# A change to a kernel

A Trainium2 kernel in raw Bass. Each change is traced through the code before it is run; then its result is given, and at the end why.

## The inputs

From the reference program:

~~~python
D_MODEL = 1024
BATCH = 1
SEQ = 512
DEPTH = 2
N_A = DEPTH // 2
N_B = DEPTH - N_A
POOL_WINDOWS = (2, 4, 8, 16)
POOL_GROUP = D_MODEL // len(POOL_WINDOWS)
N_HEADS = 16
HEAD_DIM = 64
N_KV_GROUPS = 4
HEADS_PER_GROUP = N_HEADS // N_KV_GROUPS
CMP_STRIDE = 16
CMP_LEN = 2 * CMP_STRIDE
CMP_HIDDEN = 128
SLC_BLOCK = 64
N_SELECT = 16
WINDOW = 512
Q_BLOCK = 64
N_BRANCH = 3
ROPE_THETA = 500000.0
ROT_DIM = HEAD_DIM // 4
D_FF = 2816
CONV_W = 3
PLE_DIM = 256
EPS = 1e-6
NEG = -1e30
FORCE_SCORE = 1e4
N_Q_HEADS = 8
N_KV_HEADS = 2
GROUP = N_Q_HEADS // N_KV_HEADS
WINDOW_2 = 128
ATTN_BLOCK = WINDOW_2
Q_WIDTH = N_Q_HEADS * HEAD_DIM
KV_WIDTH = N_KV_HEADS * HEAD_DIM
NUM_BUCKETS = 32
MAX_DISTANCE = 128
CONV_CHANNELS = D_MODEL // 2
CONV_WIDTH = 31
EVEN_IN = Q_WIDTH + 2 * KV_WIDTH + 2 * CONV_CHANNELS
EVEN_CAT = Q_WIDTH + CONV_CHANNELS
LRU_WIDTH = D_MODEL
LRU_HEADS = 8
LRU_BLOCK = LRU_WIDTH // LRU_HEADS
LRU_CONV_WIDTH = 4
RG_LRU_C = 8.0
RMS_EPS = 1e-6
LN_EPS = 1e-5
def setup_inputs(seed=0):
    out = dict(first_inputs(seed))
    for name, value in second_inputs(seed + 1).items():
        if name != "x":
            out[name + "_2"] = value
    return out
def setup_inputs(seed=0):
    import zlib
    import numpy as np
    out = dict(_drawn_inputs(seed))
    spreads = {}
    factors = {'norm_kv': 4.431,
     'cmp_pos_k': 8.0,
     'ffn_conv_b': 2.669,
     'norm_ple': 5.079,
     'norm_ffn1_2': 4.685,
     'norm_mix_2': 3.375,
     'norm_ffn2_2': 5.568,
     'attn_sinks_2': 27.675,
     'conv_ln_g_2': 22.066,
     'conv_ln_b_2': 22.727,
     'gate_a_b_2': 47.764,
     'gate_x_b_2': 31.503,
     'norm_final_2': 22.041,
     'conv_b_b_2': 8.0,
     'lru_conv_b_2': 4.387,
     'rel_bias_2': 3.17}
    for name, (base, spread) in spreads.items():
        noise = np.random.default_rng([zlib.crc32(name.encode()), seed]).standard_normal(out[name].shape)
        drawn = base * np.exp(spread * noise) if base else spread * noise
        out[name] = jnp.asarray(drawn.astype(out[name].dtype))
    for name, factor in factors.items():
        out[name] = (out[name] * factor).astype(out[name].dtype)
    return out
~~~

## The kernel

This version passes the check below. Parts that the changes do not touch are left out, as marked.

~~~python
from contextlib import ExitStack
import concourse.bass as bass
import numpy as np
from concourse import mybir
F32 = mybir.dt.float32
F32R = mybir.dt.float32r
BF16 = mybir.dt.bfloat16
I32 = mybir.dt.int32
ALU = mybir.AluOpType
ACT = mybir.ActivationFunctionType
AX = mybir.AxisListType.X
P = 128
T = 512
# ... lines 14 to 19 left out
SLOT = 16
# ... lines 21 to 24 left out
QK_SCALE = HD ** -0.5
# ... lines 26 to 28 left out
CS = 16
NCMP = T // CS - 1
NC = 32
TAPS = 31
PAD = 3
CC = 4
# ... lines 35 to 41 left out
VEC_LIST = [
# ... lines 43 to 46 left out
    ("cb_w", TAPS * CC), ("cb_b", 4), ("ln_g", 4), ("ln_b", 4), ("lru_w", 32), ("lru_b", 8), ("ga_b", 8),
# ... lines 48 to 93 left out
        STAGE_ORDER.append("attn")
    if _name == "ple1":
        STAGE_ORDER.append("final1")
STAGE_ORDER.append("final2")
NEXT_PREP = {"pool": "up0", "down0": "ple0", "ple0": "kv", "wout0": "up1", "down1": "ple1", "ple1": "final1",
             "final1": "up2", "down2": "mixe", "wout1": "up3", "down3": "up4", "down4": "mixo", "wout2": "up5",
             "down5": "final2"}
BAND = P + CS
EARLY = 4
FINAL_ONE = {0: range(0, 2), 1: range(2, 5), NF - 2: range(5, ND)}
HALF_POOL = SLOT * P // 2
ROPE_FREE = [FREE0["kproj"] + 5 + _r for _r in range(4)] + [None] + [FREE0["qproj"] + 1 + _r for _r in range(8)]
ROT_HALF = HD // 8
def rot_count(r):
    return 4 * 16 * len([k for k in range(r % 2, r + 1, 2) if k != 4])
CS_SHIFTED, CS_DONE = NT + 1 + 2, 2 * NT + 1 + 5 + 1
T_ORDER = (0, 2, 3, 1)
USES = ((0,), (1,), (2, 3))
SLOTS = 4
CS_BANKS = (2, 3, 4, 7)
FLIP_BANKS = (1, 2, 7, 3)
ACC_BANKS = {1: 5, 2: 6}
Q_BANKS = (0, 1, 6)
E_UNITS = 8
E_SPANS = (4 * P, 3 * P)
PE_TAPS = 19
TAPS_EACH, LN_AT = 7, (4, 6)
SCORE_AT = ((0, 0, P), (0, P, 2 * P), (1, 0, 2 * P), (1, 2 * P, 2 * P))
UNITS = 2 * NH
FIRST_TAPS, EIN_TAPS = 8, {1: 5, 2: 8, 3: 8, 4: 8, 5: 7}
TAP_STEPS = [(1, _t) for _t in range(FIRST_TAPS)]
# ... lines 125 to 131 stand in the diff
LAM_STEPS = 18
def use_span(x):
    return sum(NT - kb for kb in USES[x]) * P
def use_at(x, kb):
    return sum(NT - k for k in USES[x] if k < kb) * P
def unit(u):
    s, b = u // 2, u % 2
    return s, b, 2 * (s // 8) + s % 2
def x_before(prep):
    return ND * PREP_OF[prep]
def pairs(eng, n, body, peel=0):
    if n > 2:
        for i in range(peel):
            body(i)
        with eng.Fori(peel, n - 1) as i:
            body(i)
        body(n - 1)
    else:
        for i in range(n):
            body(i)
def build(nc, a, stop_after=None):
    with ExitStack() as ctx:
        def sb(name, shape, dt=F32, to=ctx):
            return to.enter_context(nc.sbuf_tensor(name, shape, dt))
        def sem(name):
            return ctx.enter_context(nc.semaphore(name))
        x = sb("x", [P, ND, T])
        with ExitStack() as part:
            probs = [sb(f"probs{i}", [P, 10 * P], to=part) for i in range(3)]
            pc_hi = sb("pc_hi", [P, NG, T], F32R, to=part)
            pc_lo = sb("pc_lo", [P, NG, T], F32R, to=part)
# ... lines 163 to 241 left out
        with ExitStack() as part:
# ... lines 243 to 257 left out
            glu = sb("glu", [P, CC, TAPS - 1 + T], to=part)
            cy = sb("cy", [P, CC, T], to=part)
            tap_diag = sb("tap_diag", [P, PE_TAPS, P], to=part)
# ... lines 261 to 323 left out
        glu_sig, glu_done, y_seed, y_tap, y_tap_first, y_made = (
            sem(n) for n in ("glu_sig", "glu_done", "y_seed", "y_tap", "y_tap_first", "y_made"))
        y_part = sem("y_part")
        part_of_tap = [tap_parts[:, i] for i in range(6)]
# ... lines 328 to 330 left out
        ln_mm, ln_vec, ln_sq, ln_act, ln_hi, ln_lo = (
            sem(n) for n in ("ln_mm", "ln_vec", "ln_sq", "ln_act", "ln_hi", "ln_lo"))
# ... lines 333 to 350 left out
        def col(name, m):
            at = VC[name] + m
            return vec[:, at:at + 1] if isinstance(at, int) else vec[:, bass.ds(at, 1)]
# ... lines 354 to 437 left out
        def _(pe):
# ... lines 439 to 550 left out
            def turn_rs(count):
                pe.wait_ge(rs_done, count)
# ... lines 553 to 763 left out
            def even():
# ... lines 765 to 811 left out
                    elif x == 0:
                        pe.wait_ge(v_kept, 2)
                    else:
                        pe.wait_ge(y_tap, MOVED_AT[1])
                    for kb in (2 * x, 2 * x + 1):
                        for t in range(kb, min(kb + 2, NT)):
                            to, at = (kb % 2 * 2 + t - kb) * P, P if t == kb else 0
                            mm = pe.transpose(bank[4 + x][:, to:to + P], eprobs[u % 3][:, t, at:at + P], ident[:])
                    mm.then_inc(turned, 1)
                def pv(u, x):
                    r, half = u // 2, u % 2
                    if half == 0 and x == 0:
                        if r:
                            pe.wait_ge(o_lo_done, ND + r)
                        else:
                            pe.wait_ge(y_tap, MOVED_AT[2])
                    pe.wait_ge(kept_a, 2 * u + x + 1)
                    for kb in (2 * x, 2 * x + 1):
                        n, at = min(2, NT - kb) * P, x * 4 * P + kb % 2 * 2 * P
                        mm = pe.matmul(bank[6][:, kb * P:kb * P + n], vz[:, half, kb], eturned[u % 3][:, at:at + n],
                                       start=half == 0 and kb == 0, stop=half == 1 and kb == NT - 1, skip_group_check=True)
                    mm.then_inc(pv_done, 1)
                def taps(first, last):
                    for tap in range(first, min(last, PE_TAPS)):
                        if tap == 0:
                            pe.wait_ge(taps_made, 1)
                            pe.wait_ge(glu_zero, 1)
                            pe.wait_ge(glu_done, CC)
                        mm = pe.matmul(bank[MISC][:], tap_diag[:, tap], glu[:, CC - 1, tap:tap + T], start=tap == 0,
                                       stop=tap == PE_TAPS - 1)
                        if tap == PE_TAPS - 1:
# ... lines 843 to 849 stand in the diff
                    for c in range(CC):
                        if i:
                            pe.wait_ge(ln_sq, c + 1)
                        mm = pe.matmul(bank[LN][:], ones[:], (cy[:, c], squares_of[c])[i], start=c == 0, stop=c == CC - 1)
                    mm.then_inc(ln_mm, 1)
                def output(chunks, ks, end=False):
                    j = J0["wout1"]
                    for n in chunks:
                        pe.wait_ge(w_lo_done, j + 1 + n // 2)
                        pe.wait_ge(exp_done, 5 * (E_UNITS - 1 + n // 2))
                        for k in ks:
                            if k >= CC:
                                pe.wait_ge(ln_lo, k - CC + 1)
                            else:
                                pe.wait_ge(o_lo_done, ND + k + 1)
                            mm = three(bank[n][:], *tile_of((j + n // 2) % 2, n % 2 * ND + k), e_hi[:, k], e_lo[:, k],
                                       k == 0, k == CC - 1)
                        if end:
                            mm.then_inc(seg_done, 1)
                made = 0
                for u in range(E_UNITS + 1):
                    if u < E_UNITS:
                        for t in range(NT):
                            qk(u, t)
                    if u == 0:
                        turn_values()
                    for x in range(2):
                        if u >= 2:
                            turn(u - 2, x)
                        if u >= 3:
                            pv(u - 3, x)
                        count = TAPS_EACH // 2 + x * (TAPS_EACH % 2)
                        taps(made, made + count)
                        made += count
                    if u in LN_AT:
                        layer_sums(LN_AT.index(u))
# ... lines 886 to 894 left out
                output((0, 1), (6, 7, 3), end=True)
                output((2, 3), (4, 5, 6, 7, 3), end=True)
# ... lines 897 to 965 left out
        def _(act):
            def split_w(j, count=None, segs=None):
                if j >= n_jobs:
                    return
                act.wait_ge(w_loaded[j % 2], 16 * (j // 2 + 1) if count is None else count)
# ... lines 971 to 973 left out
                act.activation(w_hi[j % 2][:, 0:n], w_raw[j % 2][:, 0:n], ACT.Copy).then_inc(w_hi_done, 1)
            def wait_apart(s, count):
                act.wait_ge(s, count)
                if not isinstance(count, int):
                    act.wait_ge(const_set, 3)
            def root(prep):
                n = PREP_OF[prep]
                act.wait_ge(stat_done, n + 1)
                act.activation(rs[:], bank[STAT][:], ACT.Sqrt, bias=eps[:, 0:1], scale=1.0 / D).then_inc(root_done, 1)
            def final_root():
                n = PREP_OF["final2"]
                act.wait_ge(stat_done, n + 1)
                act.activation(rs[:, 0:NT], bank[STAT][:, 0:NT], ACT.Sqrt, bias=eps[:, 0:1], scale=1.0 / D).then_inc(root_done, 1)
# ... lines 987 to 990 left out
            def hi_of_x(prep, m):
                act.activation(h_hi[:, m], x[:, m], ACT.Copy, scale=col(GAIN[prep], m)).then_inc(h_hi_done, 1)
# ... lines 993 to 1006 left out
            def conv_up(l):
# ... lines 1008 to 1011 left out
                def body(i):
                    for u in range(2):
# ... lines 1014 to 1021 left out
                        for g in (1, 0):
                            wait_apart(acc_free, FREE0[stage] + 2 * f + 2)
                            act.activation(bank[CONV_A + g][:], taps_in[:, g, PAD:], ACT.Identity,
                                           bias=col(f"conv{l}_b", g * NF + f), scale=col(f"conv{l}_2", g * NF + f))\
# ... lines 1026 to 1029 left out
                        act.activation(act_hi[:, f], hid[:, u], ACT.Copy).then_inc(act_hi_done, 1)
                pairs(act, NF // 2, body, peel=1 - l)
            def glu_up(n):
                stage = f"up{n}"
                n0, j0, s0 = n * NF, J0[stage], SEG0[stage]
                def body(i):
                    for u in range(2):
# ... lines 1037 to 1049 left out
                        act.activation(act_hi[:, f], hid[:, u], ACT.Copy).then_inc(act_hi_done, 1)
# ... lines 1051 to 1064 left out
            def squares_of_both(m):
# ... lines 1066 to 1069 left out
                act.activation(silu_g[:], x[:, m], ACT.Square, scale=col("final1", m)).then_inc(sq_done, 1)
            def hi_of_two(m):
                if m == 0:
                    act.wait_ge(fold_set, 3)
                act.activation(input_of(2, m)[0], x[:, m], ACT.Copy, scale=gain_two[:, m:m + 1]).then_inc(h_hi_done, 1)
            def roots_of_both():
                n = PREP_OF["final1"]
                act.wait_ge(stat_done, n + 1)
                act.activation(rs[:], bank[STAT][:], ACT.Sqrt, bias=eps_two[:, 0:1], scale=1.0 / D).then_inc(root_done, 1)
                act.wait_ge(stat_done, n + 2)
                act.activation(rs_one[:], bank[CONV_A][:], ACT.Sqrt, bias=eps[:, 0:1], scale=1.0 / D).then_inc(root_done, 1)
            def ple(l):
# ... lines 1082 to 1084 left out
                for k in range(2):
                    act.activation(p_hi[:, k], taps_in[:, k, PAD:], ACT.Copy).then_inc(p_hi_done, 1)
# ... lines 1087 to 1089 left out
                for m in range(ND):
# ... lines 1091 to 1098 left out
                    if l == 0:
                        act.wait_ge(x_ready, x_before(nxt) + m + 1)
                        act.activation(h2_hi[:, m], x[:, m], ACT.Copy, scale=col("kv", m)).then_inc(h2_hi_done, 1)
# ... lines 1102 to 1111 left out
            def start():
# ... lines 1113 to 1121 left out
                act.activation(t_sum[:, 1], t_sum[:, 0], ACT.Sqrt, bias=eps[:, 0:1], scale=1.0 / D).then_inc(tok_root, 1)
                act.wait_ge(tok_inv, 1)
                act.wait_ge(band_loaded, 16)
                act.activation(band_rs[:, 3], band[:, 1], ACT.Copy, scale=t_sum[:, 2, 3:4]).then_inc(band_a, 1)
                act.wait_ge(w_loaded[0], 16)
                act.activation(w_hi[0][:, 0:HALF_POOL], w_raw[0][:, 0:HALF_POOL], ACT.Copy).then_inc(half_hi_done, 1)
            def pool():
                def average_hi(m):
                    act.wait_ge(pool_u_done, m + 1)
                    act.activation(h_hi[:, m], bank[4 + m % 4][:], ACT.Copy, scale=col("mix0", m)).then_inc(pool_hi_done, 1)
# ... lines 1132 to 1138 left out
                act.activation(w_hi[0][:, HALF_POOL:], w_raw[0][:, HALF_POOL:], ACT.Copy).then_inc(w_hi_done, 1)
# ... lines 1140 to 1151 left out
            def attention_inputs():
# ... lines 1153 to 1157 left out
                for m in range(ND):
                    act.activation(h_hi[:, m], x[:, m], ACT.Copy, scale=col("mix1", m)).then_inc(h_hi_done, 1)
                for j in range(J0["kproj"] + 2, J0["qproj"]):
                    split_w(j)
                def key_his(r):
                    act.wait_ge(roped, r + 1)
                    for half in range(2):
                        src, g = slice(half * HD, (half + 1) * HD), 2 * (r % 2) + half
                        for to in (src, slice((1 - half) * HD, (2 - half) * HD)):
                            act.activation(kst[to, r // 2, g, 0], kT[src, r], ACT.Copy).then_inc(k_hi_done, 1)
                act.wait_ge(rs_col_done, 1)
                for t in range(NT):
                    act.wait_ge(seg_done, SEG0["vproj"] + t + 2)
                    act.activation(vst[:, t, :, :, 0:HD], bank[t][:].rearrange("p (b g d) -> p b g d", b=2, g=NG), ACT.Copy,
                                   scale=rs_col[:, t:t + 1]).then_inc(v_hi_done, 1)
# ... lines 1173 to 1181 left out
                act.activation(cpos_b[:], bank[STAT][:, NG * NC::256], ACT.Copy).then_inc(cmp_act, 1)
# ... lines 1183 to 1192 left out
                def query_his(c):
# ... lines 1194 to 1196 left out
                    for half in range(2):
                        rows = slice(half * HD, (half + 1) * HD)
                        act.activation(oq[rows, 2 * c + half], query_of[c][rows], ACT.Copy).then_inc(q_hi_done, 1)
# ... lines 1200 to 1208 left out
            def attention():
# ... lines 1210 to 1218 left out
                def keep_hi(u, x):
# ... lines 1220 to 1224 left out
                    act.activation(w_hi[spare][:, at:at + span], bank[4 + n % 2][:, 0:span], ACT.Copy).then_inc(u_hi, 1)
                def keep_half(s):
# ... lines 1227 to 1229 left out
                    act.activation(e4[0:HD, s % 2], bank[6 + s % 2][HD:P], ACT.Copy).then_inc(half_kept, 1)
                def out_hi(c):
                    act.wait_ge(o_sum, 2 * c + 2)
                    act.activation(o_hi[:, c], o_f[c % 2][:], ACT.Copy).then_inc(o_hi_done, 1)
                def compressed_hi(t):
                    act.wait_ge(cs_turned, t + 1)
                    act.activation(pc_hi[:, :, t * P:(t + 1) * P],
                                   bank[4 + t][:].rearrange("p (g q) -> p g q", g=NG), ACT.Copy).then_inc(cs_hi, 1)
                act.wait_ge(vc_zero, 1)
                act.wait_ge(cmp_vec, 3)
                for r in range(4):
# ... lines 1241 to 1243 left out
                    act.activation(to, src, ACT.Copy).then_inc(vc_hi_done, 1)
# ... lines 1245 to 1279 left out
            def even():
                def first_products(start, end):
                    for tap in range(start, end):
                        if tap == 0:
                            act.wait_ge(glu_zero, 1)
                        if tap >= 6:
                            act.wait_ge(y_tap_first, tap - 5)
                        act.activation(part_of_tap[tap % 6], glu[:, 0, tap:tap + T], ACT.Copy, scale=col("cb_w", tap * CC))\
                            .then_inc(y_part, 1)
                for c in range(6):
# ... lines 1290 to 1292 left out
                    if c < 4:
# ... lines 1294 to 1296 left out
                        to = bank[ACC_BANKS[c]][:] if c in ACC_BANKS else cy[:, c]
                        act.activation(to, glu[:, c, TAPS - 1:], ACT.Identity, bias=col("cb_b", c),
                                       scale=col("cb_w", (TAPS - 1) * CC + c)).then_inc(y_seed, 1)
                    if c >= 1:
                        first_products(6 * (c - 1), 6 * c)
                act.activation(ident_r[:], ident[:], ACT.Copy).then_inc(ident_kept, 1)
                for i in range(4):
                    act.wait_ge(flipped, i + 1)
                    act.activation(eb_hi[:, 2 * i:2 * i + 2].rearrange("p h s -> p (h s)"), bank[FLIP_BANKS[i]][:], ACT.Copy,
                                   scale=1.0 / QK_SCALE).then_inc(bias_hi, 1)
                split_w(J0["wout1"])
                act.wait_ge(zeroed, 2)
                act.wait_ge(v_turned, 1)
                for half in range(2):
                    cols = slice(half * HD, (half + 1) * HD)
                    act.activation(vz[:, half, :, cols], bank[4][:].rearrange("p (t q) -> p t q", t=NT)[:, :, cols], ACT.Copy)\
                        .then_inc(v_kept, 1)
                def exps(u):
                    st = estat[:, u % 2]
                    act.wait_ge(nmax_done, u + 1)
                    if u == 0:
                        act.wait_ge(y_tap_first, TAPS - 1)
                    if u >= 3:
                        act.wait_ge(turned, 2 * (u - 2))
                    for t in range(NT):
                        n = P if t == 0 else 2 * P
                        act.activation(eprobs[u % 3][:, t, 2 * P - n:], score_of(u, t), ACT.Exp, bias=st[:, 1, t:t + 1],
                                       scale=QK_SCALE, accum_out=st[:, 2, t:t + 1]).then_inc(exp_done, 1)
                    act.activation(st[:, 0], st[:, 1], ACT.Exp, bias=sinks[:, u:u + 1]).then_inc(exp_done, 1)
                def keep(u, x):
                    act.wait_ge(turned, 2 * u + x + 1)
                    if u >= 3:
                        act.wait_ge(pv_done, 2 * (u - 3) + x + 1)
                    at, n = x * 4 * P, E_SPANS[x]
                    act.activation(eturned[u % 3][:, at:at + n], bank[4 + x][:, 0:n], ACT.Copy).then_inc(kept_a, 1)
                def silu_of(c):
                    act.wait_ge(ln_vec, CC + 2 + c)
                    act.activation(cy[:, c], cy[:, c], ACT.Silu, bias=col("ln_b", c), scale=col("ln_g", c)).then_inc(ln_act, 1)
# ... lines 1335 to 1342 stand in the diff
                        out_hi((u - 5) // 2)
                    if u >= 2:
# ... lines 1345 to 1350 stand in the diff
                            act.activation(squares_of[c], cy[:, c], ACT.Square).then_inc(ln_sq, 1)
                    if u == LN_AT[1]:
                        split_w(J0["wout1"] + 1)
                act.wait_ge(ln_mm, 2)
                act.activation(rs[:], bank[LN][:], ACT.Sqrt, bias=eps[:, 1:2], scale=1.0 / (CC * P)).then_inc(ln_act, 1)
                keep(6, 0)
                keep(6, 1)
                out_hi(2)
                keep(7, 0)
                keep(7, 1)
                for c in range(CC):
                    silu_of(c)
                    cast_of(c)
                out_hi(3)
            def lam_exp():
                act.wait_ge(lam_vec, 1)
                act.activation(lt[:, 1], lt[:, 0], ACT.Exp, scale=-1.0).then_inc(lam_act, 1)
            def odd():
                def split_gate_weights(g):
                    j = J0["lgate"] + g
                    act.wait_ge(w_loaded[j % 2], 16 * (j // 2 + 1))
                    act.activation(lg_hi[g][:], w_raw[j % 2][:, 0:ND * P], ACT.Copy).then_inc(w_hi_done, 1)
                def seed(c):
                    act.wait_ge(acc_free, FREE0["rec"] + c + 1)
                    act.activation(rc[:, c], taps_in[:, c % 2, PAD:], ACT.Identity, bias=col("lru_b", c),
                                   scale=col("lru_w", 3 * ND + c)).then_inc(r_seed, 1)
                def hi_of_rec(c):
                    act.wait_ge(r_tap, 3 * c + 3)
                    act.activation(r_hi[:, c], rc[:, c], ACT.Copy).then_inc(rc_hi, 1)
                def gates_of(c):
                    for g, (to, bias) in enumerate(((ra, "ga_b"), (ri, "gx_b"))):
                        act.wait_ge(lgate_done, 2 * c + g + 1)
                        act.activation(to[:, c], bank[4 + (2 * c + g) % 4][:], ACT.Sigmoid, bias=col(bias, c)).then_inc(g_sig, 1)
                def exps(pair):
                    for c in pair:
# ... lines 1386 to 1388 left out
                        act.activation(expv[:, c % 4], ra[:, c], ACT.Exp, scale=sp8[:, c:c + 1]).then_inc(l_exp, 1)
                    for c in pair:
                        act.wait_ge(l_exp, c + 1)
                        act.activation(ra[:, c], ra[:, c], ACT.Tanh, scale=sp4[:, c:c + 1]).then_inc(l_tanh, 1)
# ... lines 1393 to 1401 left out
                def hi_of_y(c):
                    act.wait_ge(y_done, c + 1)
                    act.activation(r_hi[:, c], y_of[c], ACT.Copy).then_inc(y_hi, 1)
# ... lines 1405 to 1487 left out
        def _(dve):
            def split_w(j, count=None):
                if j >= n_jobs:
                    return
                dve.wait_ge(w_hi_done, j + 1 if count is None else count)
# ... lines 1493 to 1500 left out
            def split_x(prep, m):
                dve.wait_ge(h_hi_done, H_COUNT[prep] + m + 1)
                dve.scalar_tensor_tensor(out=h_lo[:, m], in0=x[:, m], scalar=col(GAIN[prep], m),
                                         in1=h_hi[:, m].bitcast(F32), op0=ALU.mult, op1=ALU.subtract).then_inc(h_lo_done, 1)
            def add_to_x(prep, m, acc, factor):
                dve.scalar_tensor_tensor(out=x[:, m], in0=acc, scalar=factor, in1=x[:, m], op0=ALU.mult,
                                         op1=ALU.add).then_inc(x_ready, 1)
# ... lines 1508 to 1527 left out
            def pool():
                def average_lo(m):
                    dve.wait_ge(pool_hi_done, m + 1)
                    dve.scalar_tensor_tensor(out=h_lo[:, m], in0=bank[4 + m % 4][:], scalar=col("mix0", m),
                                             in1=h_hi[:, m].bitcast(F32), op0=ALU.mult, op1=ALU.subtract)\
                        .then_inc(pool_lo_done, 1)
                def residual(m):
                    dve.wait_ge(x_loaded[m // (ND // 2)], 16)
                    dve.wait_ge(seg_done, m + 1)
                    add_to_x("up0", m, bank[m % 4][:], col("pool_scale", m))
# ... lines 1538 to 1561 left out
            def conv_up(l):
# ... lines 1563 to 1568 left out
                def body(i):
                    for u in range(2):
# ... lines 1571 to 1576 left out
                        for n, (tap, g) in enumerate(((1, 1), (1, 0), (0, 1), (0, 0))):
                            if tap == 1:
# ... lines 1579 to 1581 left out
                            acc, back = bank[CONV_A + g][:], 2 - tap
                            dve.scalar_tensor_tensor(out=acc, in0=taps_in[:, g, PAD - back:PAD - back + T],
                                                     scalar=col(f"conv{l}_{tap}", g * NF + f), in1=acc,
                                                     op0=ALU.mult, op1=ALU.add).then_inc(tapped, 1)
# ... lines 1586 to 1639 left out
            def final_one(chunks):
# ... lines 1641 to 1645 left out
                for m in chunks:
                    dve.wait_ge(h_hi_done, H_COUNT["up2"] + ND)
                    dve.wait_ge(h_lo_done, H_COUNT["up2"] + ND)
                    dve.scalar_tensor_tensor(out=x[:, m], in0=x[:, m], scalar=col("final1", m), in1=rs_one[:], op0=ALU.mult,
# ... lines 1650 to 1685 left out
            def key_lo(m):
                dve.wait_ge(h2_hi_done, m + 1)
                dve.scalar_tensor_tensor(out=h2_lo[:, m], in0=x[:, m], scalar=col("kv", m),
                                         in1=h2_hi[:, m].bitcast(F32), op0=ALU.mult, op1=ALU.subtract).then_inc(h2_lo_done, 1)
            def angles(part):
# ... lines 1691 to 1693 left out
                if part == 2:
# ... lines 1695 to 1697 left out
                    dve.tensor_scalar(ang[1][:], ang[0][:], col("freq", 0), None, ALU.mult).then_inc(trig_step, 1)
                if part == 3:
                    dve.wait_ge(trig_step, 3)
                    dve.tensor_scalar(ang[0][:], ang[1][:], 1.0 / TWO_PI, MAGIC, ALU.mult, ALU.add).then_inc(trig_step, 1)
                    dve.wait_ge(trig_step, 4)
                    dve.tensor_scalar(ang[0][:], ang[0][:], -MAGIC, None, ALU.add).then_inc(trig_step, 1)
                for i, c in enumerate((C1, C2, C3)):
                    if part == 4 + i // 2:
                        dve.wait_ge(trig_step, 5 + i)
                        dve.scalar_tensor_tensor(out=ang[2 if i == 2 else 1][:], in0=ang[0][:], scalar=-c, in1=ang[1][:],
                                                 op0=ALU.mult, op1=ALU.add).then_inc(trig_step, 1)
# ... lines 1709 to 1713 left out
                if part == 7:
                    dve.wait_ge(trig_step, 10)
                    dve.scalar_tensor_tensor(out=ang[3][:], in0=ang[2][:], scalar=np.pi / 2, in1=ang[0][:], op0=ALU.add,
                                             op1=ALU.add).then_inc(trig_step, 1)
# ... lines 1718 to 1727 left out
            def rope_end(r, out):
# ... lines 1729 to 1739 left out
                if r == 4:
                    for half in range(2):
                        rows = slice(half * HD, (half + 1) * HD)
                        ins = dve.tensor_tensor(out[rows, :, half, 0:NCMP], t[rows, half::2], c[rows, half::2, 0:NCMP],
                                                ALU.add)
                        if half:
                            ins.then_inc(roped, 1)
                else:
                    dve.tensor_tensor(out, t, c, ALU.add).then_inc(roped, 1)
# ... lines 1749 to 1762 left out
            def attention_inputs():
                def query_in_lo(m):
                    dve.wait_ge(h_hi_done, H_COUNT["kv"] + m + 1)
                    dve.scalar_tensor_tensor(out=h_lo[:, m], in0=x[:, m], scalar=col("mix1", m),
# ... lines 1767 to 1837 left out
            def attention():
                dve.wait_ge(gates_done, 1)
                count = 0
                def step(ins):
                    nonlocal count
                    ins.then_inc(cs_vec, 1)
                    count += 1
# ... lines 1845 to 1859 left out
                for i in range(2):
                    dve.wait_ge(cs_exp, i + 1)
                    step(dve.tensor_reduce(cstat[:, 0, 2 * i:2 * i + 2].rearrange("p t s -> p (t s)"), e[i], AX, ALU.add))
                dve.wait_ge(cs_vec, count)
                step(dve.tensor_scalar(sums, sums, 1e-30, None, ALU.max))
                dve.wait_ge(cs_vec, count)
                step(dve.reciprocal(facs, sums))
                dve.wait_ge(cs_vec, count)
                step(dve.tensor_tensor(facs, facs, gates[:, :, 0:NH], ALU.mult))
                dve.wait_ge(cs_vec, count)
                for i in range(2):
                    step(dve.tensor_tensor(e[i], e[i], f[i].unsqueeze(2).broadcast_to([P, 2 * NH, NC]), ALU.mult))
                assert count == CS_DONE + 1
# ... lines 1873 to 1920 left out
                dve.wait_ge(u_hi, n + 1)
                dve.tensor_tensor(w_lo[spare][:, at:at + span], bank[4 + n % 2][:, 0:span],
                                  w_hi[spare][:, at:at + span].bitcast(F32), ALU.subtract).then_inc(u_lo, 1)
            def add_halves(s):
                c, half = s // 2, s % 2
                if half == 0 and c >= 2:
                    dve.wait_ge(o_lo_done, c - 1)
                dve.wait_ge(half_kept, s + 1)
                dve.tensor_tensor(o_f[c % 2][half * HD:(half + 1) * HD], bank[6 + s % 2][0:HD], e4[0:HD, s % 2], ALU.add)\
                    .then_inc(o_sum, 1)
            def residual(stage):
                nxt = NEXT_PREP[stage]
                for q in range(4):
                    if (stage, q) not in (("wout1", 0), ("wout2", 0)):
                        split_w(J0[stage] + q + 1)
                    for m in (2 * q, 2 * q + 1):
                        dve.wait_ge(seg_done, SEG0[stage] + m + 1)
                        add_to_x(nxt, m, bank[m % 4][:], 1.0)
                        split_x(nxt, m)
            def final():
                n = PREP_OF["final2"]
                dve.wait_ge(root_done, n + 1)
                dve.reciprocal(rs[:, NT:2 * NT], rs[:, 0:NT]).then_inc(rs_done, 1)
                dve.wait_ge(rs_done, n + 1)
                dve.wait_ge(act_lo_done, 6 * NF)
                for t in range(NT):
                    dve.tensor_scalar(hid[:, 0, t * P:(t + 1) * P], ident[:], rs[:, NT + t:NT + t + 1], None, ALU.mult)\
                        .then_inc(fold_set, 1)
                dve.wait_ge(stat_done, n + 2)
                for m in range(ND):
                    dve.scalar_tensor_tensor(out=x[:, m], in0=x[:, m], scalar=col("final2", m), in1=bank[CONV_A][:],
# ... lines 1952 to 1970 stand in the diff
                        acc = bank[ACC_BANKS[c]][:] if held else cy[:, c]
                        out = acc if held and i < MOVED_AT[c] - 1 else cy[:, c]
                        dve.scalar_tensor_tensor(out=out, in0=glu[:, c, tap:tap + T], scalar=col("cb_w", tap * CC + c),
                                                 in1=acc, op0=ALU.mult, op1=ALU.add).then_inc(y_tap, 1)
                    tapped_now += count
                dve.memset(glu[:, :, 0:TAPS - 1], 0.0).then_inc(glu_zero, 1)
                for q in range(6):
                    split_w(J0["ein"] + q + 1)
                    if q == 0:
                        norm_factors("mixe")
                    for n in (2 * q, 2 * q + 1):
                        dve.wait_ge(seg_done, SEG0["ein"] + n + 1)
                        c = n // 2
                        to = eq[:, n - 8] if n >= 8 else hid[:, c % 2] if n % 2 == 0 else taps_in[:, c % 2, PAD:]
                        dve.tensor_tensor(to, bank[n % 4][:], rs[:], ALU.mult).then_inc(acc_free, 1)
                    if q < 4:
                        dve.wait_ge(glu_sig, q + 1)
                        dve.tensor_tensor(glu[:, q, TAPS - 1:], hid[:, q % 2], taps_in[:, q % 2, PAD:], ALU.mult)\
                            .then_inc(glu_done, 1)
                    if q == 4:
                        dve.wait_ge(e_loaded, 16 * 5)
                        dve.wait_ge(diag_mm, 1)
                        dve.tensor_tensor(diag[:], bank[MISC][0:8, 0:BLOCK_F + 1], outside[:], ALU.add).then_inc(diag_vec, 1)
                        dve.tensor_scalar(nsinks[:], sinks[:], -1.0, None, ALU.mult).then_inc(diag_vec, 1)
                    if q in EIN_TAPS:
                        conv_taps(EIN_TAPS[q])
                dve.wait_ge(zeroed, 1)
                dve.wait_ge(seg_done, SEG0["einv"] + 1)
                for half in range(2):
                    rows = slice(half * HD, (half + 1) * HD)
                    dve.tensor_tensor(kz[rows, half], bank[0][rows], rs[rows], ALU.mult).then_inc(k_kept, 1)
# ... lines 2002 to 2009 left out
                conv_taps(6)
                dve.wait_ge(seg_done, SEG0["einv"] + 2)
                dve.tensor_tensor(hid[:, 0], bank[4][:], rs[:], ALU.mult).then_inc(acc_free, 1)
                split_w(J0["wout1"])
                def maxima(u, ts):
                    st = estat[:, u % 2]
                    dve.wait_ge(qk_done, 4 * u + ts[-1] + 1)
                    for t in ts:
                        dve.tensor_reduce(st[:, 0, t:t + 1], score_of(u, t), AX, ALU.max, negate=True).then_inc(max_done, 1)
                    if NT - 1 in ts:
                        dve.wait_ge(max_done, 4 * u + 4)
                        dve.wait_ge(diag_vec, 2)
                        dve.tensor_scalar(st[:, 1], st[:, 0], QK_SCALE, nsinks[:, u:u + 1], ALU.mult, ALU.min).then_inc(nmax_done, 1)
                def factor(u):
                    st = estat[:, u % 2]
                    dve.wait_ge(exp_done, 5 * (u + 1))
                    if u >= 2:
                        dve.wait_ge(e_norm, 4 * (u - 1))
                    dve.tensor_tensor(st[:, 2], st[:, 2], st[:, 0], ALU.add).then_inc(fac_done, 1)
                    dve.wait_ge(fac_done, 2 * u + 1)
                    dve.reciprocal(st[:, 3], st[:, 2]).then_inc(fac_done, 1)
                def keep_o(r):
                    dve.wait_ge(o_hi_done, ND + r + 1)
                    dve.tensor_tensor(e_lo[:, r], bank[6][:], e_hi[:, r].bitcast(F32), ALU.subtract)\
                        .then_inc(o_lo_done, 1)
                for u in range(E_UNITS):
                    if u in (5, 7):
                        keep_o((u - 5) // 2)
                    maxima(u, (0, 1))
                    conv_taps(1)
                    maxima(u, (2, 3))
                    if u == LN_AT[0] + 1:
                        dve.wait_ge(ln_mm, 1)
# ... lines 2043 to 2049 stand in the diff
                dve.wait_ge(ln_act, 1)
                dve.reciprocal(rs[:], rs[:]).then_inc(ln_vec, 1)
                keep_o(2)
                dve.wait_ge(ln_vec, CC + 1)
                for c in range(CC):
                    dve.tensor_tensor(cy[:, c], cy[:, c], rs[:], ALU.mult).then_inc(ln_vec, 1)
                for c in range(CC):
                    dve.wait_ge(ln_hi, c + 1)
                    dve.tensor_tensor(e_lo[:, CC + c], cy[:, c], e_hi[:, CC + c].bitcast(F32), ALU.subtract).then_inc(ln_lo, 1)
                keep_o(3)
            def lam_factors():
                lam = vec[:, VC["lam"]:VC["lam"] + ND]
                count = 0
                def step(ins):
                    nonlocal count
                    ins.then_inc(lam_vec, 1)
                    count += 1
                    dve.wait_ge(lam_vec, count)
                step(dve.scalar_tensor_tensor(out=lt[:, 0], in0=lam, scalar=-1.0, in1=lam, op0=ALU.mult, op1=ALU.max))
                dve.wait_ge(lam_act, 1)
                step(dve.tensor_scalar(lt[:, 2], lt[:, 1], 2.0, None, ALU.add))
                step(dve.reciprocal(lt[:, 2], lt[:, 2]))
                step(dve.tensor_tensor(lt[:, 3], lt[:, 1], lt[:, 2], ALU.mult))
                step(dve.tensor_tensor(lt[:, 4], lt[:, 3], lt[:, 3], ALU.mult))
                step(dve.tensor_scalar(lt[:, 5], lt[:, 4], 1.0 / 17, None, ALU.mult))
                for d in (15, 13, 11, 9, 7, 5, 3):
                    step(dve.scalar_tensor_tensor(out=lt[:, 5], in0=lt[:, 5], scalar=1.0 / d, in1=lt[:, 4], op0=ALU.add,
                                                  op1=ALU.mult))
                step(dve.scalar_tensor_tensor(out=lt[:, 5], in0=lt[:, 5], scalar=1.0, in1=lt[:, 3], op0=ALU.add, op1=ALU.mult))
                step(dve.tensor_scalar(lt[:, 2], lam, -1.0, 0.0, ALU.mult, ALU.max))
                step(dve.scalar_tensor_tensor(out=lt[:, 0], in0=lt[:, 5], scalar=2.0, in1=lt[:, 2], op0=ALU.mult, op1=ALU.add))
                step(dve.tensor_scalar(sp4[:], lt[:, 0], 4.0, None, ALU.mult))
                step(dve.tensor_scalar(sp8[:], lt[:, 0], -8.0, None, ALU.mult))
                assert count == LAM_STEPS
            def odd():
# ... lines 2085 to 2094 left out
                def conv(c):
                    src = taps_in[:, c % 2]
                    dve.wait_ge(r_seed, c + 1)
                    for i, tap in enumerate((2, 1, 0)):
                        if i:
                            dve.wait_ge(r_tap, 3 * c + i)
                        dve.scalar_tensor_tensor(out=rc[:, c], in0=src[:, tap:tap + T], scalar=col("lru_w", tap * ND + c),
                                                 in1=rc[:, c], op0=ALU.mult, op1=ALU.add).then_inc(r_tap, 1)
                def scan(c):
                    dve.wait_ge(l_mul, c + 1)
                    dve.scalar_tensor_tensor(out=ri[:, c], in0=expv[:, c % 4], scalar=1.0, in1=ri[:, c], op0=ALU.add,
                                             op1=ALU.mult).then_inc(l_ri, 1)
                    dve.wait_ge(l_ri, c + 1)
                    dve.tensor_tensor_scan(rc[:, c], expv[:, c % 4], ri[:, c], 0.0, ALU.mult, ALU.add).then_inc(l_scan, 1)
# ... lines 2109 to 2204 left out
        def _(pool):
# ... lines 2206 to 2210 left out
            def add(prep, m):
# ... lines 2212 to 2219 left out
                pool.tensor_tensor(sq_sum[:], sq_sum[:], square, ALU.add).then_inc(sq_added, 1)
            def squares(prep):
                clear(prep)
                for m in range(ND):
                    add(prep, m)
            def squares_of_both():
# ... lines 2226 to 2228 left out
                for m in range(ND):
# ... lines 2230 to 2233 left out
                    pool.tensor_tensor(sq_sum[:], sq_sum[:], sq[:], ALU.add).then_inc(sq_added, 1)
                    pool.wait_ge(sq_done, done + 2 * m + 2)
                    pool.wait_ge(sq_added, added + 2 * m + 2)
                    pool.tensor_tensor(sq_sum_two, sq_sum_two, silu_g[:], ALU.add).then_inc(sq_added, 1)
# ... lines 2238 to 2245 left out
            def down(n):
                prep = NEXT_PREP[f"down{n}"]
                clear(prep)
                if prep == "final2":
                    for m in range(ND - 1):
                        add(prep, m)
                else:
                    pairs(pool, ND // 2, lambda i: [add(prep, 2 * i + u) for u in range(2)])
# ... lines 2254 to 2292 left out
                        if u >= 3:
                            pool.wait_ge(u_scaled, NT * (u - 2))
                        pool.tensor_tensor(st[:, 3], st[:, 2], gates[:, :, (1 + b) * NH + s], ALU.mult).then_inc(u_fac, 1)
                        pool.wait_ge(u_fac, u)
                        for t in T_ORDER:
                            at, n = t * (t + 1) // 2 * P, (t + 1) * P
                            e = probs[(u - 1) % 3][:, at:at + n]
                            pool.tensor_scalar(e, e, st[:, 3, t:t + 1], 1.0, ALU.mult, ALU.mult).then_inc(u_scaled, 1)
                    if u >= 9 and u % 4 == 1:
                        out_lo((u - 9) // 4)
            def out_lo(c):
                pool.wait_ge(o_hi_done, c + 1)
                pool.tensor_tensor(o_lo[:, c], o_f[c % 2][:], o_hi[:, c].bitcast(F32), ALU.subtract).then_inc(o_lo_done, 1)
            def even():
                pool.wait_ge(h_lo_done, H_COUNT["mixe"] + 1)
                pool.memset(kz[:], 0.0).then_inc(zeroed, 1)
                pool.memset(vz[:], 0.0).then_inc(zeroed, 1)
                at = VC["cb_w"] + CC - 1
                taps = vec[:, at:at + CC * (PE_TAPS - 1) + 1:CC].unsqueeze(2).broadcast_to([P, PE_TAPS, P])
                pool.tensor_tensor(tap_diag[:], ident[:].unsqueeze(1).broadcast_to([P, PE_TAPS, P]), taps, ALU.mult)\
                    .then_inc(taps_made, 1)
                pool.wait_ge(glu_zero, 1)
                pool.wait_ge(glu_done, 1)
                pool.wait_ge(y_seed, 1)
                for tap in range(TAPS - 1):
                    pool.wait_ge(y_part, tap + 1)
                    if tap:
                        pool.wait_ge(y_tap_first, tap)
                    pool.tensor_tensor(cy[:, 0], cy[:, 0], part_of_tap[tap % 6], ALU.add).then_inc(y_tap_first, 1)
                for u in range(E_UNITS):
                    pool.wait_ge(fac_done, 2 * u + 2)
# ... lines 2324 to 2329 stand in the diff
                    pool.wait_ge(rc_hi, c + 1)
                    pool.tensor_tensor(r_lo[:, c], rc[:, c], r_hi[:, c].bitcast(F32), ALU.subtract).then_inc(rc_lo, 1)
                def gated(c):
                    pool.wait_ge(g_sig, 2 * c + 2)
                    pool.tensor_tensor(ri[:, c], ri[:, c], rc[:, c], ALU.mult).then_inc(l_in, 1)
                def rooted(c):
                    pool.wait_ge(l_sqrt, c + 1)
                    pool.wait_ge(l_in, c + 1)
                    pool.tensor_tensor(ri[:, c], ri[:, c], rc[:, c], ALU.mult).then_inc(l_mul, 1)
                for c in range(4):
                    lo_of_rec(c)
                gated(0)
                gated(1)
                lo_of_rec(4)
                gated(2)
                gated(3)
                lo_of_rec(5)
                lo_of_rec(6)
                rooted(0)
                rooted(1)
                lo_of_rec(7)
                rooted(2)
                rooted(3)
                gated(4)
                gated(5)
                rooted(4)
                rooted(5)
                gated(6)
                gated(7)
                def lo_of_y(c):
                    pool.wait_ge(y_hi, c + 1)
# ... lines 2361 to 2396 left out
def pool_bands():
    since = np.arange(BAND)[None, :] - np.arange(P)[:, None]
    out = np.zeros((2, len(POOL_WINDOWS), P, BAND), np.float32)
    for g, w in enumerate(POOL_WINDOWS):
        inside = (since >= 0) & (since < w)
        count = np.minimum(np.arange(BAND) + 1, w).astype(np.float32)
        out[0, g] = inside / count[None, :] - (since == 0)
        out[1, g] = inside / np.float32(w) - (since == 0)
    return np.ascontiguousarray(out.transpose(2, 0, 1, 3))
def compression_masks():
    t = np.arange(P)[:, None, None] + P * np.arange(NT)[None, :, None]
    end = CS * np.arange(NC) + 2 * CS - 1
    seen = (end <= t) & (np.arange(NC) < NCMP)
# ... lines 2410 to 2442 left out
def layout(i):
    a = {k: np.asarray(v) for k, v in i.items()}
    cols = lambda v: np.asarray(v).reshape(-1, P).T
    parts = {
# ... lines 2447 to 2450 left out
        "final2": a["norm_final_2"], "cb_w": a["conv_b_w_2"][0], "cb_b": a["conv_b_b_2"][0], "ln_g": a["conv_ln_g_2"][0],
# ... lines 2452 to 2484 left out
    glu = np.stack([ga, gb], 1).transpose(0, 2, 1, 3, 4).reshape(4, P, SLOT * P)
    out["w_ein"] = np.concatenate([glu, jobs(heads(e[:, 0:512], E_ORDER, 1))], 0)
# ... lines 2487 to 2522 left out
~~~

## The check

Each version is built for the chip and then run in the instruction-level simulator with its race detector on. The run must end, and the outputs must be finite and agree with the reference within bounds. A version can fail by a data race, a semaphore race, a deadlock, NaN or inf, wrong values, a read of memory that it has not written, or a refusal by the build. The simulator fills memory that was never written with NaN and refuses most reads of bytes that still belong to an earlier tile. The race detector takes semaphore waits and drains, with what follows from them, as order. Queue order serves between TensorE's matmuls and transposes, except in the row-tile case below; on another engine it does not order a compute instruction's write after an earlier compute instruction's read, whatever the distance. It also counts as data races, when nothing orders them, two engines on one PSUM bank and 32-partition quadrant, reads included; two matmuls from different row tiles of one tiling mode into one bank and quadrant; and two Pool instructions in which different Q7 cores both read or both write the same 16 partitions, the cores being counted from each operand's start partition. A wait on an engine's compute instruction covers its earlier compute instructions. Most reads of SBUF or PSUM bytes last written under another tensor's name are refused, padding included.

## Change 1, to the kernel above

~~~diff
--- before.py
+++ after.py
@@ -125,7 +125,8 @@
 for _t in range(TAPS - 1 - FIRST_TAPS):
     TAP_STEPS += [(1, FIRST_TAPS + _t), (2, _t)]
 TAP_STEPS += [(2, _t) for _t in range(TAPS - 1 - FIRST_TAPS, TAPS - 1)]
-TAP_STEPS += [(CC - 1, _t) for _t in range(PE_TAPS, TAPS)]
+TAP_STEPS += [(CC - 1, TAPS - 1)]
+LAST_TAPS = TAPS - 1 - PE_TAPS
 TAP_PLACE = {_s: _i for _i, _s in enumerate(TAP_STEPS)}
 IN_BANK = sum(EIN_TAPS.values()) + 6
 MOVED_AT = {_c: 1 + max(_i for _i, _s in enumerate(TAP_STEPS[:IN_BANK]) if _s[0] == _c) for _c in (1, 2)}
@@ -843,7 +844,7 @@
                             mm.then_inc(y_made, 1)
                 def layer_sums(i):
                     if i == 0:
-                        pe.wait_ge(y_tap_first, TAPS - 1)
+                        pe.wait_ge(y_tap_first, TAPS - 1 + LAST_TAPS)
                         pe.wait_ge(y_tap, len(TAP_STEPS))
                     else:
                         pe.wait_ge(ln_vec, CC)
@@ -1335,8 +1336,16 @@
                 def cast_of(c):
                     act.wait_ge(ln_act, 2 + c)
                     act.activation(e_hi[:, CC + c], cy[:, c], ACT.Copy).then_inc(ln_hi, 1)
+                def last_products(start, end):
+                    for i in range(start, min(end, LAST_TAPS)):
+                        act.wait_ge(y_tap_first, TAPS - 1 + i - 5)
+                        tap, place = PE_TAPS + i, (TAPS - 1 + i) % 6
+                        act.activation(part_of_tap[place], glu[:, CC - 1, tap:tap + T], ACT.Copy, scale=col("cb_w", tap * CC + CC - 1))\
+                            .then_inc(y_part, 1)
                 def out_hi(r):
                     act.wait_ge(pv_done, 4 * (r + 1))
+                    if r == 0:
+                        act.wait_ge(y_tap_first, TAPS - 1 + LAST_TAPS)
                     act.activation(e_hi[:, r], bank[6][:], ACT.Copy).then_inc(o_hi_done, 1)
                 for u in range(E_UNITS):
                     if u in (5, 7):
@@ -1345,6 +1354,7 @@
                         keep(u - 2, 0)
                         keep(u - 2, 1)
                     exps(u)
+                    last_products(4 * u, 4 * u + 4)
                     if u == LN_AT[0] + 1:
                         for c in range(CC):
                             act.wait_ge(ln_vec, c + 1)
@@ -1952,19 +1962,20 @@
                                              op0=ALU.mult, op1=ALU.mult).then_inc(out_ready, 1)
             def even():
                 tapped_now = 0
-                def conv_taps(count):
+                def conv_taps(count, end=len(TAP_STEPS) - 1):
                     nonlocal tapped_now
-                    count = min(count, len(TAP_STEPS) - tapped_now)
+                    count = min(count, end - tapped_now)
                     for i in range(tapped_now, tapped_now + count):
                         c, tap = TAP_STEPS[i]
                         if (c, tap - 1) in TAP_PLACE:
                             dve.wait_ge(y_tap, TAP_PLACE[c, tap - 1] + 1)
-                        else:
+                        elif c != CC - 1:
                             dve.wait_ge(glu_zero, 1)
                             dve.wait_ge(glu_done, c + 1)
                             dve.wait_ge(y_seed, c + 1)
                         if tap == TAPS - 1:
                             dve.wait_ge(y_made, 1)
+                            dve.wait_ge(y_tap_first, TAPS - 1 + LAST_TAPS)
                             dve.tensor_tensor(cy[:, c], cy[:, c], bank[MISC][:], ALU.add).then_inc(y_tap, 1)
                             continue
                         held = c in ACC_BANKS and i < MOVED_AT[c]
@@ -2043,7 +2054,7 @@
                         for c in range(CC):
                             dve.scalar_tensor_tensor(out=cy[:, c], in0=bank[LN][:], scalar=-1.0 / (CC * P), in1=cy[:, c],
                                                      op0=ALU.mult, op1=ALU.add).then_inc(ln_vec, 1)
-                    conv_taps(7 if u < LN_AT[0] else len(TAP_STEPS))
+                    conv_taps(7, len(TAP_STEPS) - (u < LN_AT[0]))
                     if u == LN_AT[1] + 1:
                         split_w(J0["wout1"] + 1)
                     factor(u)
@@ -2324,6 +2335,13 @@
                     for t in range(NT):
                         e = eprobs[u % 3][:, t, P if t == 0 else 0:]
                         pool.tensor_scalar(e, e, estat[:, u % 2, 3, t:t + 1], 1.0, ALU.mult, ALU.mult).then_inc(e_norm, 1)
+                    for i in range(4 * u, min(4 * u + 4, LAST_TAPS)):
+                        if i == 0:
+                            pool.wait_ge(y_seed, CC)
+                        pool.wait_ge(y_part, TAPS - 1 + i + 1)
+                        pool.wait_ge(y_tap_first, TAPS - 1 + i)
+                        pool.tensor_tensor(cy[:, CC - 1], cy[:, CC - 1], part_of_tap[(TAPS - 1 + i) % 6], ALU.add)\
+                            .then_inc(y_tap_first, 1)
                 pool.wait_ge(ln_mm, 2)
             def odd():
                 def lo_of_rec(c):
~~~

### Trace

1. Hunks in order.
- Constants: `TAP_STEPS` keeps one channel-3 entry, (3, 30). New `LAST_TAPS` = 31 - 1 - 19 = 11.
- PE `layer_sums(0)`: the `y_tap_first` count rises from 30 to 41, and `len(TAP_STEPS)` changes value.
- ACT: new `last_products` writes `part_of_tap` slots from `glu[:, 3]` and increments `y_part`. `out_hi(0)` waits for `y_tap_first` 41.
- ACT loop: `last_products(4 * u, 4 * u + 4)` follows `exps(u)`.
- DVE `conv_taps`: new `end` argument, the start waits are skipped for channel 3, and a `y_tap_first` wait precedes the bank[MISC] add.
- DVE loop: `conv_taps(7, len(TAP_STEPS) - (u < LN_AT[0]))`.
- Pool: for i in 4u..4u+3 below 11, adds a part into `cy[:, 3]` and increments `y_tap_first`.

2. Constants. The list has 8 entries (1,0..7), 44 interleaved, 8 of (2,22..29), then (3,30): 60 + 1 = 61. `IN_BANK` = 5+8+8+8+7+6 = 42. The last channel-1 step below 42 is index 40, and the last channel-2 step is index 41, so `MOVED_AT` = {1: 41, 2: 42}. These lie in the unchanged prefix. Channel 3 is covered once: PE taps 0..18, new taps 19..29 (i = 0..10), and tap 30 in the seed. Tap coverage closes.

3. `y_part` and `y_tap_first` handshake. The first channel takes both to 30. For i = 0, ACT waits `y_tap_first` 25, already met because `exps(0)` waits for 30. It writes slot 30 % 6 = 0, whose last reader was Pool tap 24, the 25th increment. For i = 5 the slot is 35 % 6 = 5 and the wait is 30, which covers Pool tap 29 in slot 5. For i = 10 the slot is 4 and the wait is 35, covering Pool i = 4 (slot 34 % 6 = 4, increment to 35). Slot reuse is ordered. Pool i waits `y_part` 31+i and `y_tap_first` 30+i, so its read-modify-write of `cy[:, 3]` waits for its own predecessor. `pool.wait_ge(y_seed, CC)` covers the ACT seed. Both adds have SBUF operands, legal on Pool.

4. Does this handshake deadlock? Pool u=0 needs `fac_done` 2, from DVE `factor(0)`, which needs `exp_done` 5 and so only `exps(0)`. Pool then needs `y_part` 31..34, which ACT issues right after `exps(0)`. At u=1, ACT i = 4..7 needs counts 29..32, and Pool passes 34 in u=0. At u=2, i = 8..10 needs 33..35, all before 38. Pool reaches 41 in u=2. `out_hi(0)` runs at u=5 and DVE's add at u=4, both later. No cycle appears.

5. Placement of `tap_parts`. Its declaration is in left-out lines, so whether those bytes overlap `eprobs` (the u == 0 wait in `exps`) or `e_hi` (the new `out_hi` wait) cannot be settled. The verdict does not rest on it.

6. DVE `conv_taps`, run by hand. The default `end` is 60. Before the unit loop `tapped_now` = 42.
- u=0: `conv_taps(1)` gives 43; `conv_taps(7, 60)` gives 50.
- u=1: 51, then 58.
- u=2: 59, then min(7, 1) gives 60.
- u=3: min(1, 0) = 0, and min(7, 0) = 0. It stays 60.
- u=4: `conv_taps(1)` gives 0. `conv_taps(7, 61)` gives 1: step 60 runs, waiting `y_made` 1 and `y_tap_first` 41, then `cy[:, 3] += bank[MISC]`. `tapped_now` = 61 and `y_tap` = 61.

Is u=5 idle? `conv_taps(1)` still has `end` = 60, so `count = min(count, end - tapped_now)` = min(1, -1) = -1. `range(61, 60)` is empty, but `tapped_now += count` sets it back to 60. The later `conv_taps(7, 61)` then computes min(7, 1) = 1 and runs step 60 again. The same happens at u=6 and u=7. The bank[MISC] partial is added four times in total.

7. What orders the repeated add at u=5? Immediately before it, DVE waits `ln_mm` 1 and issues, for c = 0..3, `dve.scalar_tensor_tensor(out=cy[:, c], ...).then_inc(ln_vec, 1)`. The repeat is `dve.tensor_tensor(cy[:, c], cy[:, c], bank[MISC][:], ALU.add)` with c = 3. In front of it `(3, 29)` is absent from `TAP_PLACE` and the `elif c != CC - 1` arm is skipped. Only `y_made` 1 and `y_tap_first` 41 are waited for, both met earlier. No wait on `ln_vec` 4 separates the write of `cy[:, 3]` from the next DVE instruction's read of it. The Trainium skill's VectorE page states that the DRAIN does not make a same-engine read-after-write safe and that a semaphore is needed. This pair is unordered.

8. Across engines at u=5, ACT runs `act.wait_ge(ln_vec, c + 1)` and then `act.activation(squares_of[c], cy[:, c], ACT.Square)`. For c = 3 it is released by `ln_vec` 4, the centring write itself. The repeated DVE write of `cy[:, 3]` comes after that increment and waits on nothing from ACT such as `ln_sq`. ACT's read and DVE's write are unordered in either direction. This is a second race on the same 2 KiB per partition.

9. Is the u=4 add clean? Pool's additions are complete at 41 and the PE partial at `y_made`. PE `layer_sums(0)` waits `y_tap` 61, reached exactly by this add. It is ordered, so the first fault is at u=5. The u=6 and u=7 repeats also write `cy[:, 3]`.

10. Weighing. The fourfold add would also corrupt channel block 3 after its mean was removed, giving wrong values. That shows only at the final comparison. The missing order in steps 7 and 8 holds on every schedule and is met during the run at u=5. No deadlock was found before it, as no cycle appears in step 4. The forecast is a data race on `cy[:, 3]`.

Verdict before the run: it fails with a data race (chance of passing: 3 in 100).

### Result

The version failed with a data race.

~~~text
RaceCondition: Single-core race (core 0)
READ(cy) without proper synchronization with prior op WRITE(cy) which is DVE instruction #1250, but this READ is only synchronized with DVE instructions through #1245.
Prior Instruction I-15422 : DVE TensorScalarPtr out=[dt.float32@cy_set+1536:[[2048, 128], [1, 512]]] in=[dt.float32@bank7_set:[[512, 128], [1, 512]], -0.001953125, dt.float32@cy_set+1536:[[2048, 128], [1, 512]]] op0=AluOpType.mult reverse0=False op1=AluOpType.add reverse1=False apply_transpose=False is_tensor_scalar_addr=False is_scalar_tensor_tensor=True is_tensor_tensor_scan=False negate_second_output=False  update:S[ln_vec]++1
Current Instruction I-15425 : DVE TensorTensor wait:S[y_tap_first]>=41 out=[dt.float32@cy_set+1536:[[2048, 128], [1, 512]]] in=[dt.float32@cy_set+1536:[[2048, 128], [1, 512]], dt.float32@bank7_set:[[512, 128], [1, 512]]] op=AluOpType.add  update:S[y_tap]++1
~~~

## Trying a fix

Steps 6 and 7 hold. I-15422 is the c = 3 centring write, #1250; I-15425 is the repeated bank7 add into `cy[:, 3]`, synchronized only through #1245. The negative `count` rewinds `tapped_now`. A repair must floor `count` at zero; another semaphore wait would keep the duplicate adds.

~~~diff
--- before.py
+++ after.py
@@ -1965,5 +1965,5 @@
                 def conv_taps(count, end=len(TAP_STEPS) - 1):
                     nonlocal tapped_now
-                    count = min(count, end - tapped_now)
+                    count = max(0, min(count, end - tapped_now))
                     for i in range(tapped_now, tapped_now + count):
                         c, tap = TAP_STEPS[i]
~~~

At u=4 the cursor reaches 61. Every later call gets zero: `min(1, -1)` is floored and `min(7, 0)` is already zero. The bank7 add then runs once, before `layer_sums(0)`, so the unordered repeats vanish. Earlier counts do not change and no wait gains a count. The remaining risk is a fault after u=5 that the stop concealed, likely over memory whose declaration is left out. That risk looks small. Chance of passing: 92 in 100.

The patched version passed the check.

The pass confirms that flooring `count` at zero removes the reported pair and exposes no further fault in the simulator; the patched version was not run on a chip. The patch cures the fault, adds no wait and gives up none of the change. The try's "Steps 6 and 7 hold" is too broad: step 6's fourfold partial is false. The forecast's remaining risk rested on left-out declarations. The try's "A repair must floor `count` at zero" is too strict: giving `conv_taps(1)` in the unit loop the same bound as the second call would also keep `count` from going negative. That repair was not run.

## Why change 1 failed

The message shows the missing order, and the rule is on the Trainium skill's VectorE page: a DVE read straight after a DVE write of the same bytes needs a semaphore wait, since the pipeline flush after each DVE instruction is no data fence. The check also takes an explicit drain as order.

Before the change, `conv_taps` had one bound, `len(TAP_STEPS)`. Once the counter reached it, every call computed zero and issued nothing, so no add could follow the centring.

A chip would be harmed (not run). The page measured stale same-engine reads, and even in order the extra adds would corrupt channel 3.

The trace in hindsight. Steps 6 and 7 decided it: the -1 with the counter's return to 60, and the exact pair reported. One statement in step 6 is false: "The bank[MISC] partial is added four times in total." Step 60 does run four times, at u=4 to u=7. The message, however, shows bank7 under both `bank[LN]` and `bank[MISC]`, and `layer_sums(0)` starts only after the u=4 add. The partial is therefore added once, and the repeats add what the layer sums put there. The bank constants were in left-out lines. Step 10's "fourfold add" carries the same slip. The ACT race of step 8 was not reported, and the patched version lacks it, since the repeat is gone. That version's pass also settles step 5's `tap_parts` doubt for the simulator.

To carry over. When a builder-time helper gains a second, smaller end bound and keeps a running counter, evaluate its count after the larger bound has been reached. A negative count empties the loop but still moves the counter back, so a finished instruction is issued again, and its waits, already met, no longer order it.
